# Prompt window attention reworked into 64-query half blocks with 192-column score strips

A Trainium2 kernel in Tile, reviewed for correctness before it was run.

## The reference

~~~python
import jax, jax.numpy as jnp
from jax import lax
import numpy as np
D_MODEL = 1024
BATCH = 1
SEQ = 1024
DEPTH = 1
DEC_BATCH = 8
DEC_SEQ = 8
PAST_LEN = 4096
PAGE_SIZE = 128
N_HEADS = 8
N_KV_HEADS = 2
HEAD_DIM = 64
GQA_GROUP = N_HEADS // N_KV_HEADS
WINDOW = 128
ATTN_WIDTH = N_HEADS * HEAD_DIM
KV_WIDTH = N_KV_HEADS * HEAD_DIM
SCALE = HEAD_DIM ** -0.5
HG_HEADS = 4
HG_DK = 128
HG_DV = 128
HG_KEY_WIDTH = HG_HEADS * HG_DK
HG_WIDTH = HG_HEADS * HG_DV
HG_CHUNK = 64
MIX_WIDTH = ATTN_WIDTH + HG_WIDTH
IN_SPLITS = [ATTN_WIDTH, KV_WIDTH, KV_WIDTH, HG_KEY_WIDTH, HG_KEY_WIDTH, HG_WIDTH, HG_WIDTH]
IN_WIDTH = sum(IN_SPLITS)
D_FF = 2816
EPS = 1e-6
kernel_name = "hymba_swa_sink_hgrn2_macaron_step"
def rms_norm(x, g):
    xf = x.astype(jnp.float32)
    y = xf * lax.rsqrt(jnp.mean(xf * xf, axis=-1, keepdims=True) + EPS)
    return (y * g.astype(jnp.float32)).astype(x.dtype)
def swiglu(x, w_gu, w_down):
    g, u = jnp.split(x @ w_gu, 2, axis=-1)
    return (jax.nn.silu(g) * u) @ w_down
def sink_probs(s, mask, sink):
    s = jnp.where(mask, s, -jnp.inf)
    sk = sink.astype(jnp.float32)[..., None, None]
    m = jnp.maximum(jnp.max(s, axis=-1, keepdims=True), sk)
    p = jnp.exp(s - m)
    den = jnp.sum(p, axis=-1, keepdims=True) + jnp.exp(sk - m)
    return p / den
def banded_window_attention(q, k, v, sinks):
    B, L = q.shape[:2]
    W = WINDOW
    nb = L // W
    qb = q.reshape(B, nb, W, N_KV_HEADS, GQA_GROUP, HEAD_DIM).astype(jnp.float32)
    def with_prev(a):
        a = a.reshape(B, nb, W, N_KV_HEADS, HEAD_DIM).astype(jnp.float32)
        prev = jnp.pad(a, ((0, 0), (1, 0), (0, 0), (0, 0), (0, 0)))[:, :-1]
        return jnp.concatenate([prev, a], axis=2)
    kk, vv = with_prev(k), with_prev(v)
    s = jnp.einsum('bnqhgd,bnkhd->bnhgqk', qb, kk) * SCALE
    qi = jnp.arange(W)[:, None]
    kj = jnp.arange(2 * W)[None, :]
    dist = qi + W - kj
    band = (dist >= 0) & (dist <= WINDOW)
    valid = (jnp.arange(nb)[:, None, None] > 0) | (kj >= W)[None]
    mask = band[None] & valid
    p = sink_probs(s, mask[:, None, None], sinks.reshape(N_KV_HEADS, GQA_GROUP))
    out = jnp.einsum('bnhgqk,bnkhd->bnqhgd', p, vv)
    keep = min(WINDOW, L)
    return out.reshape(B, L, ATTN_WIDTH).astype(q.dtype), k[:, L - keep:], v[:, L - keep:]
def cached_window_attention(q, k, v, sinks, k_buf, v_buf):
    Bd, Ld = q.shape[:2]
    Wb = k_buf.shape[1]
    kk = jnp.concatenate([k_buf.astype(k.dtype), k], axis=1)
    vv = jnp.concatenate([v_buf.astype(v.dtype), v], axis=1)
    s = jnp.einsum('bqhgd,bkhd->bhgqk', q.astype(jnp.float32), kk.astype(jnp.float32)) * SCALE
    dist = (Wb + jnp.arange(Ld))[:, None] - jnp.arange(Wb + Ld)[None, :]
    mask = (dist >= 0) & (dist <= WINDOW)
    p = sink_probs(s, mask, sinks.reshape(N_KV_HEADS, GQA_GROUP))
    out = jnp.einsum('bhgqk,bkhd->bqhgd', p, vv.astype(jnp.float32))
    return out.reshape(Bd, Ld, ATTN_WIDTH).astype(q.dtype), kk[:, Ld:], vv[:, Ld:]
def hgrn2_chunked(q, k, logf, v, s0):
    B, L = q.shape[:2]
    C = min(HG_CHUNK, L)
    n = -(-L // C)
    pad = n * C - L
    def prep(a):
        a = jnp.pad(a, ((0, 0), (0, pad), (0, 0), (0, 0)))
        return a.reshape(B, n, C, a.shape[2], a.shape[3]).transpose(1, 0, 3, 2, 4)
    qc, kc, gc, vc = prep(q), prep(k), prep(logf), prep(v)
    causal = jnp.tril(jnp.ones((C, C), dtype=bool))[:, :, None]
    def step(S, inp):
        qb, kb, gb, vb = inp
        G = jnp.cumsum(gb, axis=2)
        diff = G[:, :, :, None, :] - G[:, :, None, :, :]
        decay = jnp.exp(jnp.where(causal, diff, -jnp.inf))
        A = jnp.einsum('bhtk,bhsk,bhtsk->bhts', qb, kb, decay)
        o = jnp.einsum('bhts,bhsv->bhtv', A, vb) + jnp.einsum('bhtk,bhkv->bhtv', qb * jnp.exp(G), S)
        G_last = G[:, :, -1:, :]
        S = jnp.exp(G_last[:, :, 0, :])[..., None] * S + jnp.einsum(
            'bhsk,bhsv->bhkv', kb * jnp.exp(G_last - G), vb)
        return S, o
    S, o = lax.scan(step, s0, (qc, kc, gc, vc))
    o = o.transpose(1, 0, 3, 2, 4).reshape(B, n * C, q.shape[2], v.shape[3])[:, :L]
    return o, S
def setup_inputs(seed: int = 0) -> dict:
    key = jax.random.key(seed)
    ks = jax.random.split(key, 24)
    f32 = jnp.float32
    win_buf = min(WINDOW, PAST_LEN)
    def nrm(k, shape, scale):
        return jax.random.normal(k, shape, f32) * scale
    def gain(k, shape):
        return 1.0 + 0.02 * jax.random.normal(k, shape, f32)
    return {
        "x_prompt": nrm(ks[0], (BATCH, SEQ, D_MODEL), 1.0),
        "x_sample": nrm(ks[1], (DEC_BATCH, DEC_SEQ, D_MODEL), 1.0),
        "cache_k_win": nrm(ks[2], (DEPTH, DEC_BATCH, win_buf, N_KV_HEADS, HEAD_DIM), 1.0),
        "cache_v_win": nrm(ks[3], (DEPTH, DEC_BATCH, win_buf, N_KV_HEADS, HEAD_DIM), 1.0),
        "state_hgrn": nrm(ks[4], (DEPTH, DEC_BATCH, HG_HEADS, HG_DK, HG_DV), 0.5),
        "w_in": nrm(ks[5], (DEPTH, D_MODEL, IN_WIDTH), D_MODEL ** -0.5),
        "b_in": nrm(ks[6], (DEPTH, IN_WIDTH), 0.02),
        "attn_sinks": nrm(ks[7], (DEPTH, N_HEADS), 0.5),
        "attn_out_norm": gain(ks[8], (DEPTH, ATTN_WIDTH)),
        "hg_lb_logits": nrm(ks[9], (DEPTH + 1, HG_KEY_WIDTH), 0.1),
        "hg_out_norm": gain(ks[10], (DEPTH, HG_DV)),
        "w_out": nrm(ks[11], (DEPTH, MIX_WIDTH, D_MODEL), MIX_WIDTH ** -0.5),
        "ffn1_w_gu": nrm(ks[12], (DEPTH, D_MODEL, 2 * D_FF), D_MODEL ** -0.5),
        "ffn1_w_down": nrm(ks[13], (DEPTH, D_FF, D_MODEL), D_FF ** -0.5),
        "ffn2_w_gu": nrm(ks[14], (DEPTH, D_MODEL, 2 * D_FF), D_MODEL ** -0.5),
        "ffn2_w_down": nrm(ks[15], (DEPTH, D_FF, D_MODEL), D_FF ** -0.5),
        "norm_ffn1_pre": gain(ks[16], (DEPTH, D_MODEL)),
        "norm_ffn1_post": gain(ks[17], (DEPTH, D_MODEL)),
        "norm_mix_pre": gain(ks[18], (DEPTH, D_MODEL)),
        "norm_mix_post": gain(ks[19], (DEPTH, D_MODEL)),
        "norm_ffn2_pre": gain(ks[20], (DEPTH, D_MODEL)),
        "norm_ffn2_post": gain(ks[21], (DEPTH, D_MODEL)),
    }
def reference(x_prompt, x_sample, cache_k_win, cache_v_win, state_hgrn,
              w_in, b_in, attn_sinks, attn_out_norm, hg_lb_logits, hg_out_norm, w_out,
              ffn1_w_gu, ffn1_w_down, ffn2_w_gu, ffn2_w_down,
              norm_ffn1_pre, norm_ffn1_post, norm_mix_pre, norm_mix_post,
              norm_ffn2_pre, norm_ffn2_post):
    f32 = jnp.float32
    lb_all = jnp.cumsum(jax.nn.softmax(hg_lb_logits.astype(f32), axis=0), axis=0)
    def run_layer(x, l, attend, s0):
        B, L = x.shape[:2]
        x = x + 0.5 * rms_norm(swiglu(rms_norm(x, norm_ffn1_pre[l]), ffn1_w_gu[l], ffn1_w_down[l]),
                               norm_ffn1_post[l])
        h = rms_norm(x, norm_mix_pre[l])
        z = h @ w_in[l] + b_in[l]
        q, k, v, hq, hf, hi, hg = jnp.split(z, [int(c) for c in np.cumsum(IN_SPLITS)[:-1]], axis=-1)
        q = q.reshape(B, L, N_KV_HEADS, GQA_GROUP, HEAD_DIM)
        k = k.reshape(B, L, N_KV_HEADS, HEAD_DIM)
        v = v.reshape(B, L, N_KV_HEADS, HEAD_DIM)
        a, k_new, v_new = attend(q, k, v, attn_sinks[l])
        a = rms_norm(a, attn_out_norm[l])
        lb = lb_all[l].reshape(HG_HEADS, HG_DK)
        hq = jax.nn.silu(hq.reshape(B, L, HG_HEADS, HG_DK).astype(f32))
        f = lb + (1.0 - lb) * jax.nn.sigmoid(hf.reshape(B, L, HG_HEADS, HG_DK).astype(f32))
        o, S = hgrn2_chunked(hq, 1.0 - f, jnp.log(f),
                             hi.reshape(B, L, HG_HEADS, HG_DV).astype(f32), s0)
        o = rms_norm(o, hg_out_norm[l]) * jax.nn.silu(hg.reshape(B, L, HG_HEADS, HG_DV).astype(f32))
        o = o.reshape(B, L, HG_WIDTH).astype(x.dtype)
        mix = jnp.concatenate([a, o], axis=-1) @ w_out[l]
        x = x + rms_norm(mix, norm_mix_post[l])
        x = x + 0.5 * rms_norm(swiglu(rms_norm(x, norm_ffn2_pre[l]), ffn2_w_gu[l], ffn2_w_down[l]),
                               norm_ffn2_post[l])
        return x, k_new, v_new, S
    yp, ys = x_prompt, x_sample
    kp, vp, sp, kd, vd, sd = [], [], [], [], [], []
    for l in range(DEPTH):
        s0p = jnp.zeros((x_prompt.shape[0], HG_HEADS, HG_DK, HG_DV), f32)
        yp, k1, v1, s1 = run_layer(yp, l, banded_window_attention, s0p)
        kp.append(k1); vp.append(v1); sp.append(s1)
        def attend_cached(q, k, v, sinks, l=l):
            return cached_window_attention(q, k, v, sinks, cache_k_win[l], cache_v_win[l])
        ys, k2, v2, s2 = run_layer(ys, l, attend_cached, state_hgrn[l].astype(f32))
        kd.append(k2); vd.append(v2); sd.append(s2)
    return (yp, ys, jnp.stack(kp), jnp.stack(vp), jnp.stack(sp), jnp.stack(kd), jnp.stack(vd), jnp.stack(sd))
_drawn_inputs = setup_inputs
def setup_inputs(seed=0):
    import zlib
    import numpy as np
    out = dict(_drawn_inputs(seed))
    spreads = {}
    factors = {'attn_sinks': 8.0,
     'attn_out_norm': 18.904,
     'hg_out_norm': 26.673,
     'norm_ffn1_pre': 3.224,
     'norm_ffn1_post': 4.64,
     'norm_mix_post': 11.33,
     'norm_ffn2_pre': 20.51,
     'norm_ffn2_post': 34.126}
    for name, (base, spread) in spreads.items():
        noise = np.random.default_rng([zlib.crc32(name.encode()), seed]).standard_normal(out[name].shape)
        drawn = base * np.exp(spread * noise) if base else spread * noise
        out[name] = __import__('jax').numpy.asarray(drawn.astype(out[name].dtype))
    for name, factor in factors.items():
        out[name] = (out[name] * factor).astype(out[name].dtype)
    return out
~~~

## The kernel before

This version passed the check below.

Parts that the change does not touch are left out, as marked.

~~~python
from contextlib import ExitStack, nullcontext
import concourse.bass as bass
import concourse.tile as tile
from concourse import mybir
from concourse._compat import with_exitstack
from concourse.masks import make_identity
F32 = mybir.dt.float32
F32R = mybir.dt.float32r
I32 = mybir.dt.int32
U8 = mybir.dt.uint8
BF16 = mybir.dt.bfloat16
AF = mybir.ActivationFunctionType
ALU = mybir.AluOpType
PSUM = bass.MemoryType.PSUM
DRAM = bass.MemoryType.DRAM
P = 128
D = 1024
KC = D // P
DFF = 2816
NJ = DFF // P
NK = NJ // 2
WIDTH = [320, 384, 384]
BLK0 = [0, 2, 5]
NPB = [2, 3, 3]
NS = 64
EPS = 1e-6
NEG = -1e30
RS = -(3 / 256) ** (1 / 15)
MAGIC = -553590190
C_F1POST, C_MPRE, C_MPOST, C_F2PRE, C_F2POST, C_BIN, C_LB, C_HGN, C_AON = (
    0, 8, 16, 24, 32, 40, 62, 70, 71)
NROWS = 75
Z_K, Z_V, Z_HQ, Z_HF, Z_HI, Z_HG = 4, 5, 6, 10, 14, 18
LEVELS = [64, 32, 16, 8, 4, 2, 1]
NRAW = 3
WARM = 12
P1 = 1.0
@with_exitstack
def tile_step(ctx: ExitStack, tc: tile.TileContext, A: dict, O: list):
    nc = tc.nc
    V, S, G, PE = nc.vector, nc.scalar, nc.gpsimd, nc.tensor
    cp = ctx.enter_context(tc.tile_pool(name="cp", bufs=1))
    pp = ctx.enter_context(tc.tile_pool(name="pp", bufs=1))
    ps = ctx.enter_context(tc.tile_pool(name="ps", bufs=1, space=PSUM))
    dr = ctx.enter_context(tc.tile_pool(name="dr", bufs=1, space=DRAM))
    cnt = [0]
    def uid(s):
        cnt[0] += 1
        return f"{s}_{cnt[0]}"
    def mmbank(s="mm"):
        return ps.tile([P, 512], F32, tag="mm", bufs=4, name=uid(s))
    def axbank(s="ax"):
        return ps.tile([P, 512], F32, tag="ax", bufs=4, name=uid(s))
    def hslot(n):
        w = WIDTH[n]
        return pp.tile([P, 4, w], F32R, tag=f"h{w}", bufs=8 if w == 384 else 4, name=uid("h"))
    def big(dt=F32, shape=(P, 4, 384)):
        return pp.tile(list(shape), dt, tag="big", bufs=12, name=uid("big"))
    class Ahead:
        def __init__(self, loads, n=2):
            self.loads, self.ready, self.n = list(loads), [], n
        def fill(self, n=None):
            while self.loads and len(self.ready) < (self.n if n is None else n):
                self.ready.append(self.loads.pop(0)())
        def next(self):
            self.fill(1)
            t = self.ready.pop(0)
            self.fill()
            return t
    def rawslot(shape=(P, KC, P)):
        return pp.tile(list(shape), F32, tag="raw", bufs=NRAW, name=uid("raw"))
# ... lines 72 to 75 left out
        for name in list(streams):
            st = streams[name]
            st[2] += st[1]
            while st[2] >= 1.0:
                st[2] -= 1.0
                if next(st[0], "end") == "end":
                    del streams[name]
                    break
    def need(name):
        st = streams.pop(name, None)
        if st is not None:
            for _ in st[0]:
                pass
    mhalf = cp.tile([P, 8], F32, name="mhalf")
    V.memset(mhalf, -0.5)
    ident = cp.tile([P, P], F32, name="ident")
    make_identity(nc, ident)
    ones = cp.tile([P, P], F32, name="ones")
    V.memset(ones, 1.0)
    junk = cp.tile([P, 512], BF16, name="junk")
    omean = cp.tile([P, P], F32, name="omean")
    V.memset(omean, 1.0 / D)
    S.activation(junk[:, :P], ones, AF.Silu)
    cols = cp.tile([P, NROWS], F32, name="cols")
    f1pre = cp.tile([P, KC], F32, name="f1pre")
    halfpost = cp.tile([P, 16], F32, name="halfpost")
    sinkb = cp.tile([P, 8], F32, name="sinkb")
    amask = cp.tile([P, 256], F32, name="amask")
    smask = cp.tile([P, 136], F32, name="smask")
    ssink = cp.tile([P, 2], F32, name="ssink")
    seqm = cp.tile([NS, 4], F32, name="seqm")
    lmask = {h: cp.tile([P, 32], U8, name=f"lm{h}") for h in LEVELS[2:]}
    ident32 = cp.tile([P, 32], F32, name="ident32")
    lb = cp.tile([P, 4], F32, name="lb")
    omlb = cp.tile([P, 4], F32, name="omlb")
    def gains():
        nc.sync.dma_start(cols, A["cols"])
        V.tensor_scalar(halfpost[:, 0:8], cols[:, C_F1POST:C_F1POST + 8], 0.5, None, op0=ALU.mult)
        V.tensor_scalar(halfpost[:, 8:16], cols[:, C_F2POST:C_F2POST + 8], 0.5, None, op0=ALU.mult)
    def mix_consts():
        nc.sync.dma_start(sinkb, A["attn_sinks"].partition_broadcast(P))
        nc.sync.dma_start(ssink, A["sample_sinks"])
        V.memset(amask, 0.0)
        G.affine_select(amask, amask, pattern=[[1, 256]], compare_op=ALU.is_ge, fill=NEG,
                        base=0, channel_multiplier=-1)
        G.affine_select(amask, amask, pattern=[[-1, 256]], compare_op=ALU.is_ge, fill=NEG,
                        base=P, channel_multiplier=1)
        tmp = pp.tile([P, 8, P], I32, tag="big", bufs=12, name="mtmp")
        tf = pp.tile([P, 8, P], F32, tag="big", bufs=12, name="mtmpf")
        col, row, x = tmp[:, 0], tmp[:, 1], tmp[:, 2]
        G.iota(col, pattern=[[1, P]], base=0, channel_multiplier=0)
        G.iota(row, pattern=[[0, P]], base=0, channel_multiplier=1)
        s5 = tmp[:, 3, 0:32]
        V.tensor_scalar(s5, row[:, 0:32], 31, None, op0=ALU.bitwise_and)
        V.tensor_tensor(x[:, 0:32], col[:, 0:32], s5, op=ALU.bitwise_xor)
        V.tensor_copy(tf[:, 1, 0:32], s5)
        V.tensor_copy(tf[:, 1, 32:64], col[:, 0:32])
        V.tensor_tensor(tf[:, 0, 0:32], tf[:, 1, 32:64], tf[:, 1, 0:32], op=ALU.is_gt)
        V.tensor_tensor(ident32, tf[:, 1, 32:64], tf[:, 1, 0:32], op=ALU.is_equal)
        for i, h in enumerate(LEVELS[2:]):
            V.tensor_scalar(tmp[:, 3, 32:64], x[:, 0:32], 4 - i, None, op0=ALU.logical_shift_right)
            V.tensor_copy(tf[:, 1, 64:96], tmp[:, 3, 32:64])
            V.scalar_tensor_tensor(lmask[h], tf[:, 1, 64:96], 1.0, tf[:, 0, 0:32],
                                   op0=ALU.is_equal, op1=ALU.mult)
        V.tensor_scalar(tmp[:, 4, 64:65], row[:, 0:1], 3, 3, op0=ALU.logical_shift_right, op1=ALU.bitwise_and)
        V.tensor_copy(tf[:, 2, 64:65], tmp[:, 4, 64:65])
        V.tensor_copy(tf[:, 3], col)
        V.tensor_scalar(seqm, tf[:NS, 3, 0:4], tf[:NS, 2, 64:65], None, op0=ALU.is_equal)
        tm2 = pp.tile([P, 4, 136], I32, tag="big", bufs=12, name="mtmp2")
        tf2 = pp.tile([P, 4, 136], F32, tag="big", bufs=12, name="mtmpf2")
        G.iota(tm2[:, 0], pattern=[[1, 136]], base=0, channel_multiplier=0)
        V.tensor_copy(tf2[:, 0], tm2[:, 0])
        G.iota(tm2[:, 1, 0:1], pattern=[[0, 1]], base=0, channel_multiplier=1)
        V.tensor_scalar(tm2[:, 1, 1:2], tm2[:, 1, 0:1], 7, None, op0=ALU.bitwise_and)
        V.tensor_copy(tf2[:, 1, 0:1], tm2[:, 1, 1:2])
        V.tensor_scalar(tf2[:, 1, 1:2], tf2[:, 1, 0:1], 128.0, None, op0=ALU.add)
        V.tensor_scalar(tf2[:, 2], tf2[:, 0], tf2[:, 1, 0:1], NEG, op0=ALU.is_lt, op1=ALU.mult)
        V.tensor_scalar(tf2[:, 3], tf2[:, 0], tf2[:, 1, 1:2], NEG, op0=ALU.is_gt, op1=ALU.mult)
        V.tensor_tensor(smask, tf2[:, 2], tf2[:, 3], op=ALU.add)
        e = cp.tile([P, 3, 4], F32, name="lbe")
        l0, l1 = cols[:, C_LB:C_LB + 4], cols[:, C_LB + 4:C_LB + 8]
        V.tensor_tensor(e[:, 2], l0, l1, op=ALU.max)
        V.tensor_tensor(e[:, 0], l0, e[:, 2], op=ALU.subtract)
        V.tensor_tensor(e[:, 1], l1, e[:, 2], op=ALU.subtract)
        with tc.issue_after(f1.copied):
            S.activation(e[:, 0:2], e[:, 0:2], AF.Exp)
        V.tensor_tensor(e[:, 2], e[:, 0], e[:, 1], op=ALU.add)
        V.reciprocal(e[:, 2], e[:, 2])
        V.tensor_tensor(lb, e[:, 0], e[:, 2], op=ALU.mult)
        V.tensor_scalar(omlb, lb, -1.0, 1.0, op0=ALU.mult, op1=ALU.add)
    def rsqrt(y, x, wk):
        t, q = wk
        def square():
            if y.shape[-1] == 1:
# ... lines 170 to 181 left out
    def small():
        return pp.tile([P, 4, 8], F32, tag="small", bufs=10, name=uid("sm"))
    made = {}
    def split(hi, lo, src, lo_eng=None):
        made['S'] = S.copy(hi, src).ins
        (lo_eng or V).tensor_tensor(lo, src, hi.bitcast(F32), op=ALU.subtract)
    def load_w(src, pool, tag, bufs, shape=(P, KC, P)):
        raw = rawslot(shape)
        nc.sync.dma_start(raw, src)
        hi = pool.tile(list(shape), F32R, tag=tag, bufs=bufs, name=uid(tag + "h"))
        lo = pool.tile(list(shape), F32R, tag=tag, bufs=bufs, name=uid(tag + "l"))
# ... lines 193 to 196 left out
    def load_up(w, c0):
        return load_w(wsrc(w, c0), pp, "wsp", 8)
    def mm3(out, a, b, first, last, resume=False):
        PE.matmul(out, a[0], b[0], start=first, stop=False, skip_group_check=resume)
        PE.matmul(out, a[0], b[1], start=False, stop=False, skip_group_check=resume)
        return PE.matmul(out, a[1], b[0], start=False, stop=last, skip_group_check=resume).ins
    def hcol(h, k, w):
        return h[0][k // 4][:, k % 4, :w], h[1][k // 4][:, k % 4, :w]
    def proj(out, wt, h, w, ks=range(KC)):
        for k in ks:
            mm3(out, (wt[0][:, k, :], wt[1][:, k, :]), hcol(h, k, w), k == 0, k == KC - 1)
    def proj_tok(banks, wt, h, n, ks):
        for i, bank in enumerate(banks):
            r = rows_of(n, i)
            for k2, k in enumerate(ks):
                hh = hcol(h, k, WIDTH[n])
                mm3(bank[:r], (hh[0][:, i * P:i * P + r], hh[1][:, i * P:i * P + r]),
# ... lines 214 to 218 left out
    def tmp2(name, shape=(P, 512)):
        return pp.tile(list(shape), F32, tag="t2", bufs=8, name=uid(name))
    def mean_root(ss, dst=None):
        w = ss.shape[-1]
        bank = axbank("rb")
        y = tmp2("rt")[:, :w]
        x = bank[:, :w]
        made = PE.matmul(x, omean, ss, start=True, stop=True)
        t = tmp2("mt")[:, :w]
        V.tensor_scalar(y.bitcast(I32), x.bitcast(I32), -0.5, float(MAGIC), op0=ALU.mult, op1=ALU.add)
        S.activation(t, y, AF.Square)
# ... lines 230 to 232 left out
        V.tensor_tensor(t, x, t, op=ALU.mult)
        q = tmp2("mq")[:, :w]
        V.scalar_tensor_tensor(q, t, -40.0 / 3 * RS ** 6, t, op0=ALU.add, op1=ALU.mult)
        end = V.scalar_tensor_tensor(x if dst is None else dst, q, 80.0 * RS ** 12, y, op0=ALU.add, op1=ALU.mult)
        return made, x, end
    def sum_squares(E, ss, sq, d):
# ... lines 239 to 241 left out
    def bcast_steps(part, w, out, add=None):
        ss = tmp2("ss")
        for d in range(KC):
            if d == 0:
                S.activation(ss[:, :w], part(d), AF.Square)
                continue
            sq = tmp2("sq")
            S.activation(sq[:, :w], part(d), AF.Square)
            sum_squares(G if add else V, ss[:, :w], sq[:, :w], d)
            if d % 3 == 0 or add:
                yield
        yield
# ... lines 254 to 293 left out
    def row_rms(n, y, blocks, sm, dst=None):
# ... lines 295 to 308 left out
        rsqrt(sm[:, 1, b0:b1], sm[:, 0, b0:b1], (sm[:, 2, b0:b1], sm[:, 3, b0:b1]))
    def gain_row(ap, scale, hf):
        g = tmp2("gb")
        nc.scalar.dma_start(g, ap[0:1, hf * 512:hf * 512 + 512].partition_broadcast(P))
        if scale is not None:
            V.tensor_scalar(g, g, scale, None, op0=ALU.mult)
        return g
    def half_n(y, hf, sm, gpost, scale):
        for i in range(3):
            S.activation(junk, y[hf][:, i], AF.Square, scale=D ** -0.5,
# ... lines 319 to 343 left out
    def pre_n(n, y, gpre, h, dst):
# ... lines 345 to 362 left out
        for d in range(KC):
# ... lines 364 to 372 left out
            if d % 2:
                yield
    def factor(SF, m, src):
        new = (lambda: hslot(1)) if m in (1, 2, 4, 5) else (lambda: big(F32R))
        hi, lo = SF[m] = new(), new()
# ... lines 378 to 438 left out
    x1T = dr.tile([P, KC, WIDTH[0]], F32, name="x1T")
    x2T = dr.tile([P, KC, WIDTH[0]], F32, name="x2T")
    x1N = [dr.tile([384, D], F32, name=f"x1N{n}") for n in range(2)]
    x2N = [dr.tile([384, D], F32, name=f"x2N{n}") for n in range(2)]
# ... lines 443 to 471 left out
    def pre_first(x, gpre, h, raws, wts):
# ... lines 473 to 486 left out
        def weight(n, k, m, e="V"):
            if k == 0:
                tiles[n] = [pp.tile([P, KC, P], F32R, tag="wsp", bufs=8, name=uid("w")) for _ in range(2)]
# ... lines 490 to 553 left out
    CHAIN = {1: ("X", True, False), 6: ("X", False, False), 7: ("X", False, False), 4: ("X", False, True),
# ... lines 555 to 557 left out
    def make_ffn(wgu, wdn, h, tag):
        f = FFN()
        f.SF, f.ys, f.pool, f.root = {}, {}, None, None
        acts = dr.tile([P, NJ, WIDTH[0]], F32, name=f"act{tag}")
        FA = dr.tile([P, NK, 7, 384], F32, name=f"fa{tag}")
        FB = dr.tile([P, NK, 4, 512], F32, name=f"fb{tag}")
        FH = dr.tile([P, NK, 2, 512], F32, name=f"fh{tag}")
# ... lines 565 to 607 left out
        def factor(u, m):
# ... lines 609 to 626 left out
            if m in (1, 2, 3, 8):
                w = pp.tile([P, 2, 512], F32R, tag="wsp", bufs=8, name=uid("w"))
            else:
                w = f.pool.tile([P, 2, 512], F32R, tag="wf", bufs=4, name=uid("w"))
# ... lines 631 to 696 left out
        def in_place(m, k, t):
            if m in halves:
                hi = pp.tile([P, 512], F32R, tag="t2", bufs=8, name=uid("fh"))
# ... lines 700 to 714 left out
        AHEAD = 4
# ... lines 716 to 755 left out
        W, AC = {}, {}
        def kept_tile(i):
            return big(F32R) if i > 7 else hslot(1)
        def begin_down():
            W[0] = Ahead([lambda k=k, hf=hf: load_w(wdn[k * 256:(k + 1) * 256, hf * 512:hf * 512 + 512].rearrange(
                "(k p) m -> p k m", p=P), pp, "wsp", 8, (P, 2, 512)) for hf in range(2) for k in range(NK)])
            def act(k):
                t = kept_tile(k).rearrange("p (k l) w -> p k l w", k=2)[:, :, :, :WIDTH[0]]
                raw = f.pool.tile([P, 2, WIDTH[0]], F32, tag="wf", bufs=4, name=uid("ar"))
# ... lines 765 to 795 left out
        SLOT = {1: 0, 5: 1, 6: 2, 2: 3, 7: 4, 4: 5, 3: 6}
        GROUPS = [range(k, min(k + 2, NK)) for k in range(0, NK, 2)]
        def begin_pair(ms, inner):
            def weight(m, ks):
                n, k0 = len(ks), ks[0]
                if m in halves:
                    hi, lo = [pp.tile([P, 2, 512], F32R, tag="wsp", bufs=8, name=uid("w")) for _ in range(2)]
# ... lines 803 to 812 left out
                hi, lo = [pp.tile([P, 2, 512], F32R, tag="wsp", bufs=8, name=uid("w")) for _ in range(2)]
                split(hi[:, :n], lo[:, :n], raw[:, :n])
                return hi, lo
            def act(m, ks):
                n, k0 = len(ks), ks[0]
                t = hslot(1).rearrange("p (k l) w -> p k l w", k=2)
                if inner:
                    raw = f.pool.tile([P, 2, 384], F32, tag="wf", bufs=4, name=uid("ar"))
                else:
                    raw = pp.tile([P, 2, 384], F32, tag="h384", bufs=8, name=uid("ar"))
# ... lines 823 to 829 left out
        def put(m, i, bank):
# ... lines 831 to 848 left out
            else:
                add(y2[0])
        def pair(ms, inner=True, each=None, last=None, late=1):
            if ms not in W:
                begin_pair(ms, inner)
            for m in ms:
# ... lines 855 to 859 left out
                for gs in [GROUPS[g:g + 1] for g in range(cut)] + [GROUPS[cut:]]:
# ... lines 861 to 863 left out
                    ops, behind = [], None
                    for i, bank in enumerate(banks):
                        ts = slice(i * P, (i + 1) * P)
                        for g, ks in enumerate(gs):
                            if i == 0:
                                ops.append((W[ms].next(), AC[ms].next()))
                            wt, a = ops[g]
                            for k2, k in enumerate(ks):
                                with tc.issue_after(behind) if behind else nullcontext():
                                    mm = mm3(bank, (a[:, k2, 1, ts], a[:, k2, 0, ts]), (wt[0][:, k2], wt[1][:, k2]),
                                             k == 0, k == NK - 1)
                        behind = mm if end and each is not None and m == ms[-1] else None
                        if end:
                            put(m, i, bank)
                            if m == ms[-1] and each is not None:
                                each(i)
                    for _ in gs:
# ... lines 881 to 892 left out
    def mixing(tp, h):
        w_in, w_out = A["w_in"], A["w_out"][0]
        def t2(shape=(P, 512)):
            return tmp2("t2", shape)
        bhi = tp.tile([P, 512], F32, tag="bhi", name="bhi")
        nc.sync.dma_start(bhi, A["b_in"][0:1, 1792:2304].partition_broadcast(P))
        own = tp.tile([P, 4, 32], BF16, tag="own", name="own")
        of = tmp2("own", (P, 4, 32))
        G.memset(of, 1.0)
        G.affine_select(of, of, pattern=[[-8, 4], [1, 32]], compare_op=ALU.is_ge, fill=0.0, base=0,
                        channel_multiplier=0)
        G.affine_select(of, of, pattern=[[8, 4], [-1, 32]], compare_op=ALU.is_ge, fill=0.0, base=7,
                        channel_multiplier=0)
        G.tensor_copy(own, of)
        Z, KX, VN, MT, M = {}, {}, {}, {}, {}
        state = [None]
        def bias(c):
            return cols[:, C_BIN + c:C_BIN + c + 1]
        def col_tile(c):
            return load_up(w_in, c * P)
        def w_in_units(n):
# ... lines 914 to 916 left out
            def tr(c, dst):
# ... lines 918 to 921 left out
                proj(bank[:, :w], wt, h[n], w, range(4, 8))
                V.tensor_scalar(dst, bank[:, :w], bias(c), None, op0=ALU.add)
                tick()
            kx = KX[n] = tp.tile([P, 512], F32, tag="kx", bufs=2, name=uid("kx"))
            vn = VN[n] = tp.tile([P, 4, P], F32, tag="vn", bufs=2, name=uid("vn"))
            if n:
                q0 = P * NPB[n - 1]
                G.tensor_copy(kx[:, :P], KX[n - 1][:, q0:q0 + P])
                G.tensor_copy(vn[:, 0], VN[n - 1][:, NPB[n - 1]])
            tr(Z_K, kx[:, P:P + w])
            vt = t2()
            tr(Z_V, vt[:, :w])
            nb = (w + P - 1) // P
            z["q"] = big()
            tr(0, z["q"][:, 0, :w])
            bank = axbank("vT")
            for i in range(nb):
                r = rows_of(n, i)
                PE.transpose(bank[:r, i * P:(i + 1) * P], vt[:, i * P:i * P + r], ident)
            for i in range(nb):
                r = rows_of(n, i)
                S.copy(vn[:r, 1 + i], bank[:r, i * P:(i + 1) * P])
            for m in range(1, 4):
                tr(m, z["q"][:, m, :w])
# ... lines 946 to 954 left out
            V.tensor_scalar(zk[:, :, :w], zf[:, :, :w], -1.0, 1.0, op0=ALU.mult, op1=ALU.add)
            z["hq"] = big()
            for a in range(4):
                tr(Z_HQ + a, z["hq"][:, a, :w])
            S.activation(z["hq"][:, :, :w], z["hq"][:, :, :w], AF.Silu)
            hv = z["v"] = big(F32, (P, 3, 512))
            banks = [mmbank() for _ in range(nb)]
            for kk in range(4):
                wt = load_w(A["w_val"][kk].rearrange("p (k m) -> p k m", k=2), pp, "wsp", 8, (P, 2, 512))
                proj_tok(banks, wt, h[n], n, (2 * kk, 2 * kk + 1))
                tick()
                tick()
            for i in range(nb):
                r = rows_of(n, i)
                V.tensor_tensor(hv[:r, i], banks[i][:r], bhi[:r], op=ALU.add)
            z["g"] = big()
            for a in range(4):
                tr(Z_HG + a, z["g"][:, a, :w])
            S.activation(z["g"][:, :, :w], z["g"][:, :, :w], AF.Silu)
            V.tensor_scalar(z["g"][:, :, :w], z["g"][:, :, :w], cols[:, C_HGN:C_HGN + 1], None, op0=ALU.mult)
        def put_mix(n, half, sl, src):
            hi, lo = MT[n][0][half], MT[n][1][half]
            S.copy(hi[:, :, sl], src)
            V.tensor_tensor(lo[:, :, sl], src, hi[:, :, sl].bitcast(F32), op=ALU.subtract)
        def finish_attn(n, o, r, sl):
            sm = small()
            S.activation(junk[:r], o[:r], AF.Square, accum_out=sm[:r, 0, 0:1])
            V.tensor_scalar(sm[:r, 0, 0:1], sm[:r, 0, 0:1], 1.0 / 512, EPS, op0=ALU.mult, op1=ALU.add)
            rsqrt(sm[:r, 1, 0:1], sm[:r, 0, 0:1], (sm[:r, 2, 0:1], sm[:r, 3, 0:1]))
            V.tensor_scalar(o[:r], o[:r], sm[:r, 1, 0:1], None, op0=ALU.mult)
            yield
            yield
            b4 = axbank("oT").rearrange("p (c t) -> p c t", c=4)
            for c in range(4):
                PE.transpose(b4[:, c, :r], o[:r, c * P:(c + 1) * P], ident[:r, :r])
            m = t2((P, 4, P))
            V.tensor_tensor(m[:, :, :r], b4[:, :, :r],
                            cols[:, C_AON:C_AON + 4].unsqueeze(2).to_broadcast([P, 4, r]), op=ALU.mult)
            put_mix(n, 0, sl, m[:, :, :r])
            yield
        def attn_block(n, b):
            zq, kx, vn = Z[n]["q"], KX[n], VN[n]
            first = n == 0 and b == 0
            nk = 1 if first else 2
            k0 = P if first else b * P
            wk = nk * P
            mask = amask[:, P:] if first else amask
            sm, mx = small(), small()
            ob = None
            def of(x, pr):
                return x.rearrange("p (g r i) -> p g r i", g=2, r=2)[:, :, pr]
            for pr in range(2):
                pt, banks = [], [axbank("sc") for _ in range(2)]
                for i in range(2):
                    for g in range(2):
                        PE.matmul(banks[g][:, i * 256:i * 256 + wk],
                                  zq[64 * g:64 * g + 64, 2 * pr + i, b * P:(b + 1) * P],
                                  kx[64 * g:64 * g + 64, k0:k0 + wk], start=True, stop=True)
                for g in range(2):
                    p = t2((P, 2, 256))
                    pt.append(p)
                    for i in range(2):
                        hd = 4 * g + 2 * pr + i
                        V.tensor_tensor_reduce(out=p[:, i, :wk], in0=banks[g][:, i * 256:i * 256 + wk], in1=mask,
                                               op0=ALU.add, op1=ALU.max, scale=1.0, scalar=NEG,
                                               accum_out=mx[:, 0, hd:hd + 1])
                V.scalar_tensor_tensor(of(sm[:, 0], pr), of(mx[:, 0], pr), 0.125, of(sinkb, pr),
                                       op0=ALU.mult, op1=ALU.max)
                V.tensor_scalar(of(sm[:, 1], pr), of(sm[:, 0], pr), -1.0, None, op0=ALU.mult)
                for g in range(2):
                    for i in range(2):
                        hd = 4 * g + 2 * pr + i
                        S.activation(pt[g][:, i, :wk], pt[g][:, i, :wk], AF.Exp, bias=sm[:, 1, hd:hd + 1],
                                     scale=0.125, accum_out=mx[:, 1, hd:hd + 1])
                V.tensor_tensor(of(sm[:, 2], pr), of(sinkb, pr), of(sm[:, 0], pr), op=ALU.subtract)
                S.activation(of(sm[:, 2], pr), of(sm[:, 2], pr), AF.Exp)
                yield
                yield
                pT = []
                for g in range(2):
                    bank = axbank("pT")
                    for kb in range(nk):
                        for i in range(2):
                            PE.transpose(bank[:, (kb * 2 + i) * P:(kb * 2 + i + 1) * P],
                                         pt[g][:, i, kb * P:(kb + 1) * P], ident)
                    t = t2()
                    (S.copy if g else V.tensor_copy)(t[:, :2 * wk], bank[:, :2 * wk])
                    pT.append(t)
                yield
                if ob is None:
                    ob = axbank("pv")
                for kb in range(nk):
                    vb = b + kb + (1 if first else 0)
                    for g in range(2):
                        PE.matmul(ob[64 * g:64 * g + 64, pr * 256:pr * 256 + 256], vn[:, vb, 64 * g:64 * g + 64],
                                  pT[g][:, kb * 256:kb * 256 + 256], start=kb == 0, stop=kb == nk - 1)
                if pr:
                    yield
            V.tensor_tensor(mx[:, 2], mx[:, 1], sm[:, 2], op=ALU.add)
            V.reciprocal(mx[:, 3], mx[:, 2])
            of_ = t2()
            S.copy(of_, ob)
            yield
            tb = axbank("pvT")
            for m in range(4):
                PE.transpose(tb[:, m * P:(m + 1) * P], of_[:, m * P:(m + 1) * P], ident)
            o = t2()
            V.tensor_tensor(o.rearrange("p (g m d) -> p m g d", g=2, m=4),
                            tb.rearrange("p (m g d) -> p m g d", m=4, g=2),
                            mx[:, 3].rearrange("p (g m) -> p m g", g=2).unsqueeze(3).to_broadcast([P, 4, 2, 64]),
                            op=ALU.mult)
            yield from finish_attn(n, o, P, slice(b * P, (b + 1) * P))
        def intra(n, res):
            z, w, pw = Z[n], WIDTH[n], NPB[n] * P
            K, Q, f = [z[i] for i in ("k", "hq", "f")]
            pool_d = big()
            D = pool_d.rearrange("p a t -> p (a t)")
            At = big(F32, (P, 3, 4, P))
            G.memset(At, 0.0)
            C = tp.tile([P, 3, 4, 32], F32, tag="cm", bufs=1, name=uid("cm"))
            Ds, off = [f[:, :, :w]], 0
            for h in (1, 2, 4, 8, 16, 32, 64):
                nx = (w if h <= 4 else pw) // (2 * h)
                Dv = Ds[-1][:, :, :2 * nx].rearrange("p a (x e) -> p a x e", e=2)
                Ds.append(D[:, off:off + 4 * nx].rearrange("p (a x) -> p a x", a=4))
                G.tensor_tensor(Ds[-1], Dv[:, :, :, 0], Dv[:, :, :, 1], op=ALU.mult)
                off += 4 * nx
            def parts(h):
                return [(P, slice(0, 3))] if n else [(P, slice(0, 2))] + ([(NS, slice(2, 3))] if h <= 4 else [])
            def blocks(s, h):
                b5 = axbank(s)[:, :384].rearrange("p (b a t) -> p b a t", b=3, a=4)
                for r, bs in parts(h):
                    for b in range(bs.start, bs.stop):
                        for a in range(4):
                            for i in range(r // 32):
                                cs = slice(b * P + 32 * i, b * P + 32 * i + 32)
                                PE.matmul(b5[32 * i:32 * i + 32, b, a], K[:, a, cs], Q[:, a, cs],
                                          start=True, stop=True)
                return b5
            b5 = blocks("ld", 1)
            for r, bs in parts(1):
                V.tensor_tensor(C[:r, bs], b5[:r, bs], ident32[:r].unsqueeze(1).unsqueeze(1).to_broadcast(
                    [r, bs.stop - bs.start, 4, 32]), op=ALU.mult)
            V.tensor_tensor(Q[:, :, :w], Q[:, :, :w], f[:, :, :w], op=ALU.mult)
            yield
            for h in reversed(LEVELS):
                if h <= 16:
                    b5 = blocks("lv", h)
                    for r, bs in parts(h):
                        nb = 4 * (bs.stop - bs.start)
                        V.copy_predicated(C[:r, bs].rearrange("p b a t -> p (b a) t"),
                                          lmask[h][:r].unsqueeze(1).to_broadcast([r, nb, 32]),
                                          b5[:r, bs].rearrange("p b a t -> p (b a) t"))
                        if (r, h) in ((NS, 4), (P, 16)):
                            for i in range(r // 32):
                                ds = slice(32 * i, 32 * i + 32)
                                G.tensor_copy(At[ds, bs, :, ds], C[ds, bs])
                else:
                    per = 3 if h == 32 else 2
                    for b0 in range(0, NPB[n], per):
                        bs = range(b0, min(b0 + per, NPB[n]))
                        b4 = axbank(f"l{h}")[:, :per * 4 * h].rearrange("p (b a t) -> p b a t", b=per, a=4)
                        for b in bs:
                            for a in range(4):
                                for c in range(0, P, 2 * h):
                                    t = b * P + c
                                    PE.matmul(b4[c:c + h, b - b0, a], K[:, a, t:t + h],
                                              Q[:, a, t + h:t + 2 * h], start=True, stop=True)
                        for c in range(0, P, 2 * h):
                            S.copy(At[c:c + h, b0:bs[-1] + 1, :, c + h:c + 2 * h], b4[c:c + h, :len(bs)])
                cols = w if h <= 4 else pw
                nx = cols // (2 * h)
                Qv, Kv = [t[:, :, :cols].rearrange("p a (x u) -> p a x u", u=2 * h) for t in (Q, K)]
                Dv = Ds.pop(0)[:, :, :2 * nx].rearrange("p a (x e) -> p a x e", e=2)
                V.tensor_tensor(Qv[:, :, :, h:], Qv[:, :, :, h:], Dv[:, :, :, 0:1].to_broadcast([P, 4, nx, h]),
                                op=ALU.mult)
                for xs in [slice(0, 1), slice(1, nx)] if h == 64 else [slice(0, nx)]:
                    G.tensor_tensor(Kv[:, :, xs, :h], Kv[:, :, xs, :h],
                                    Dv[:, :, xs, 1:2].to_broadcast([P, 4, xs.stop - xs.start, h]), op=ALU.mult)
# ... lines 1134 to 1137 left out
        def finish_hgrn(n, bank, r, c0):
            sm = small()
            o = t2((P, 4, P))
            b4 = bank.rearrange("p (a t) -> p a t", a=4)
            for a in range(4):
                S.activation(o[:r, a], b4[:r, a], AF.Square, accum_out=sm[:r, 0, a:a + 1])
            V.tensor_scalar(sm[:r, 0, :4], sm[:r, 0, :4], 1.0 / P, EPS, op0=ALU.mult, op1=ALU.add)
            rsqrt(sm[:r, 1, :4], sm[:r, 0, :4], (sm[:r, 2, :4], sm[:r, 3, :4]))
            V.tensor_tensor(o[:r], b4[:r], sm[:r, 1, :4].unsqueeze(2).to_broadcast([r, 4, P]), op=ALU.mult)
            yield
            yield
            tb = axbank("hT").rearrange("p (a t) -> p a t", a=4)
            for a in range(4):
                PE.transpose(tb[:, a, :r], o[:r, a], ident[:r, :r])
            m = t2((P, 4, P))
            V.tensor_tensor(m[:, :, :r], tb[:, :, :r], Z[n]["g"][:, :, c0:c0 + r], op=ALU.mult)
            put_mix(n, 1, slice(c0, c0 + r), m[:, :, :r])
            yield
        def hgrn_block(n, b):
            z = Z[n]
            c0 = b * P
            first = state[0] is None
            if first:
                state[0] = tp.tile([P, 4, P], F32, tag="st", name="st")
            st = state[0]
            At, Q, K, D = [M[n][i] for i in ("At", "Q", "K", "D")]
            cs = slice(c0, c0 + P)
            tb = axbank("kT").rearrange("p (a t) -> p a t", a=4)
            for a in range(4):
                PE.transpose(tb[:, a], K[:, a, cs], ident)
            kn = t2((P, 4, P))
            S.copy(kn, tb)
            yield
            if b == 0:
                yield
            ob = axbank("av")
            for a in range(4):
                PE.matmul(ob[:, a * P:(a + 1) * P], At[:, b, a], z["v"][:, b, a * P:(a + 1) * P],
                          start=True, stop=first)
                if not first:
                    PE.matmul(ob[:, a * P:(a + 1) * P], Q[:, a, cs], st[:, a], start=False, stop=True)
            yield
            ub = axbank("u").rearrange("p (a t) -> p a t", a=4)
            for a in range(4):
                PE.matmul(ub[:, a], kn[:, a], z["v"][:, b, a * P:(a + 1) * P], start=True, stop=True)
            if first:
                V.tensor_copy(st, ub)
            else:
                for a in range(4):
                    V.scalar_tensor_tensor(st[:, a], st[:, a], D[:, a, b:b + 1], ub[:, a],
                                           op0=ALU.mult, op1=ALU.add)
            yield from finish_hgrn(n, ob, P, c0)
        def sample_attn():
            n = 0
            zq, kx, vn = Z[n]["q"], KX[n], VN[n]
            def cached(src, hb):
                t = tmp2("kv", (P, 4, P))
                nc.sync.dma_start(t, A[src][0, 4 * hb:4 * hb + 4].rearrange("b w g d -> w b (g d)"))
                return t
            vsc = dr.tile([NS, P], F32, name="vsc")
# ... lines 1198 to 1211 left out
            osc = dr.tile([4, P, 64], F32, name="osc")
# ... lines 1213 to 1368 left out
    RM = [0.97, 0.92, 1.2]
    RA0, RA1, RB0, RB1 = 1.2, 0.75, 0.6, 0.8
    HEAD1, HEAD2 = 9, (5, 14, 22)
    PA, PB, PC = (1, 6, 2), (5, 3), (7, 4)
    def units(k0):
        return [(k + h * NK, k >= k0) for k in [*range(k0, NK), *range(k0)] for h in range(2)]
    first = [k + h * NK for k in range(HEAD1) for h in range(2)]
    XAT = first[3], first[4]
# ... lines 1377 to 1406 left out
    with tc.tile_pool(name="f1", bufs=1) as tp:
# ... lines 1408 to 1434 left out
    with tc.tile_pool(name="mx", bufs=1) as tp:
# ... lines 1436 to 1498 left out
    with tc.tile_pool(name="f2", bufs=1) as tp:
# ... lines 1500 to 1514 left out
_OUTS = [(768, 1024), (128, 8, 320), (128, 128), (128, 128), (1, 1, 4, 128, 128),
         (8, 120, 128), (8, 120, 128), (1, 8, 4, 128, 128), (128, 64), (64, 128)]
def _laid_out(inputs):
# ... lines 1518 to 1530 left out
    out.update(
# ... lines 1532 to 1540 left out
        sample_sinks=np.tile(np.repeat(a["attn_sinks"].reshape(2, 4).T, 8, axis=0), (4, 1)),
# ... lines 1542 to 1551 left out
def kernel(**inputs):
# ... lines 1553 to 1557 left out
    for name, a in _laid_out(inputs).items():
        arrays[f"in_{name}_dram"] = a
        A[name] = nc.dram_tensor(f"in_{name}_dram", a.shape, mybir.dt.from_np(a.dtype), kind="ExternalInput").ap()
    for i, shape in enumerate(_OUTS):
        O.append(nc.dram_tensor(f"out_{i}_dram", shape, F32, kind="ExternalOutput").ap())
# ... lines 1563 to 1567 left out
~~~

## The change

Each 128-query block of the prompt attention is split into two 64-query halves, because a half can reach only 192 of the 256 window columns. Scores, mask, softmax and exponentials then run on 192 columns instead of 256. Probabilities are transposed by half into two banks, with the 64-key blocks packed at partitions 0 or 64 so that the value matmuls can run as 64-row tiles, each row tile into a bank of its own. The two partial sums are added on the way into `of_`, and the first block skips the key blocks that lie before the sequence.

~~~diff
--- before.py
+++ after.py
@@ -33,8 +33,9 @@
 Z_K, Z_V, Z_HQ, Z_HF, Z_HI, Z_HG = 4, 5, 6, 10, 14, 18
 LEVELS = [64, 32, 16, 8, 4, 2, 1]
 NRAW = 3
 WARM = 12
+PLACE = ((0, 0, 1), (1, 0, 0))
 P1 = 1.0
 @with_exitstack
 def tile_step(ctx: ExitStack, tc: tile.TileContext, A: dict, O: list):
     nc = tc.nc
@@ -99,9 +100,9 @@
     cols = cp.tile([P, NROWS], F32, name="cols")
     f1pre = cp.tile([P, KC], F32, name="f1pre")
     halfpost = cp.tile([P, 16], F32, name="halfpost")
     sinkb = cp.tile([P, 8], F32, name="sinkb")
-    amask = cp.tile([P, 256], F32, name="amask")
+    amask = cp.tile([P, 192], F32, name="amask")
     smask = cp.tile([P, 136], F32, name="smask")
     ssink = cp.tile([P, 2], F32, name="ssink")
     seqm = cp.tile([NS, 4], F32, name="seqm")
     lmask = {h: cp.tile([P, 32], U8, name=f"lm{h}") for h in LEVELS[2:]}
@@ -114,13 +115,16 @@
         V.tensor_scalar(halfpost[:, 8:16], cols[:, C_F2POST:C_F2POST + 8], 0.5, None, op0=ALU.mult)
     def mix_consts():
         nc.sync.dma_start(sinkb, A["attn_sinks"].partition_broadcast(P))
         nc.sync.dma_start(ssink, A["sample_sinks"])
-        V.memset(amask, 0.0)
-        G.affine_select(amask, amask, pattern=[[1, 256]], compare_op=ALU.is_ge, fill=NEG,
+        band = tmp2("band", (P, 256))
+        V.memset(band, 0.0)
+        G.affine_select(band, band, pattern=[[1, 256]], compare_op=ALU.is_ge, fill=NEG,
                         base=0, channel_multiplier=-1)
-        G.affine_select(amask, amask, pattern=[[-1, 256]], compare_op=ALU.is_ge, fill=NEG,
+        G.affine_select(band, band, pattern=[[-1, 256]], compare_op=ALU.is_ge, fill=NEG,
                         base=P, channel_multiplier=1)
+        V.tensor_copy(amask[0:64], band[0:64, 0:192])
+        V.tensor_copy(amask[64:P], band[64:P, 64:256])
         tmp = pp.tile([P, 8, P], I32, tag="big", bufs=12, name="mtmp")
         tf = pp.tile([P, 8, P], F32, tag="big", bufs=12, name="mtmpf")
         col, row, x = tmp[:, 0], tmp[:, 1], tmp[:, 2]
         G.iota(col, pattern=[[1, P]], base=0, channel_multiplier=0)
@@ -994,67 +998,88 @@
             yield
         def attn_block(n, b):
             zq, kx, vn = Z[n]["q"], KX[n], VN[n]
             first = n == 0 and b == 0
-            nk = 1 if first else 2
-            k0 = P if first else b * P
-            wk = nk * P
-            mask = amask[:, P:] if first else amask
             sm, mx = small(), small()
-            ob = None
+            of_ = t2()
+            halves = (0, 1)
             def of(x, pr):
                 return x.rearrange("p (g r i) -> p g r i", g=2, r=2)[:, :, pr]
+            def cols_of(hq):
+                return slice((128, 64)[hq] if first else 0, 192)
+            def rows(par):
+                return slice(64 * par, 64 * par + 64)
             for pr in range(2):
-                pt, banks = [], [axbank("sc") for _ in range(2)]
+                pt, banks = [], [axbank("sc")[:, :384].rearrange("p (i c) -> p i c", i=2) for _ in range(2)]
                 for i in range(2):
-                    for g in range(2):
-                        PE.matmul(banks[g][:, i * 256:i * 256 + wk],
-                                  zq[64 * g:64 * g + 64, 2 * pr + i, b * P:(b + 1) * P],
-                                  kx[64 * g:64 * g + 64, k0:k0 + wk], start=True, stop=True)
+                    for hq in halves:
+                        cs = cols_of(hq)
+                        k0 = b * P + 64 * hq
+                        for g in range(2):
+                            PE.matmul(banks[g][rows(hq), i, cs],
+                                      zq[rows(g), 2 * pr + i, b * P + 64 * hq:b * P + 64 * hq + 64],
+                                      kx[rows(g), k0 + cs.start:k0 + cs.stop], start=True, stop=True)
+                parts = [(rows(hq), cols_of(hq)) for hq in halves] if first else [(slice(0, P), slice(0, 192))]
                 for g in range(2):
-                    p = t2((P, 2, 256))
-                    pt.append(p)
+                    pad = t2()
+                    p = pad[:, 64:448].rearrange("p (i c) -> p i c", i=2)
+                    pt.append((p, pad))
+                    G.memset(pad[rows(0), 448:], 0.0)
+                    G.memset(pad[rows(1), :64], 0.0)
                     for i in range(2):
                         hd = 4 * g + 2 * pr + i
-                        V.tensor_tensor_reduce(out=p[:, i, :wk], in0=banks[g][:, i * 256:i * 256 + wk], in1=mask,
-                                               op0=ALU.add, op1=ALU.max, scale=1.0, scalar=NEG,
-                                               accum_out=mx[:, 0, hd:hd + 1])
+                        for rs, cs in parts:
+                            V.tensor_tensor_reduce(out=p[rs, i, cs], in0=banks[g][rs, i, cs], in1=amask[rs, cs],
+                                                   op0=ALU.add, op1=ALU.max, scale=1.0, scalar=NEG,
+                                                   accum_out=mx[rs, 0, hd:hd + 1])
                 V.scalar_tensor_tensor(of(sm[:, 0], pr), of(mx[:, 0], pr), 0.125, of(sinkb, pr),
                                        op0=ALU.mult, op1=ALU.max)
                 V.tensor_scalar(of(sm[:, 1], pr), of(sm[:, 0], pr), -1.0, None, op0=ALU.mult)
                 for g in range(2):
                     for i in range(2):
                         hd = 4 * g + 2 * pr + i
-                        S.activation(pt[g][:, i, :wk], pt[g][:, i, :wk], AF.Exp, bias=sm[:, 1, hd:hd + 1],
-                                     scale=0.125, accum_out=mx[:, 1, hd:hd + 1])
+                        for rs, cs in parts:
+                            S.activation(pt[g][0][rs, i, cs], pt[g][0][rs, i, cs], AF.Exp, bias=sm[rs, 1, hd:hd + 1],
+                                         scale=0.125, accum_out=mx[rs, 1, hd:hd + 1])
                 V.tensor_tensor(of(sm[:, 2], pr), of(sinkb, pr), of(sm[:, 0], pr), op=ALU.subtract)
                 S.activation(of(sm[:, 2], pr), of(sm[:, 2], pr), AF.Exp)
                 yield
                 yield
-                pT = []
+                pT, tb2 = [], [axbank("pT").rearrange("p (g i s q) -> p g i s q", g=2, i=2, s=2) for _ in range(2)]
                 for g in range(2):
-                    bank = axbank("pT")
-                    for kb in range(nk):
-                        for i in range(2):
-                            PE.transpose(bank[:, (kb * 2 + i) * P:(kb * 2 + i + 1) * P],
-                                         pt[g][:, i, kb * P:(kb + 1) * P], ident)
-                    t = t2()
-                    (S.copy if g else V.tensor_copy)(t[:, :2 * wk], bank[:, :2 * wk])
+                    for i in range(2):
+                        for slot, at in ((0, (0, 64)), (1, (128, -64))):
+                            for hq in halves:
+                                if not first or at[hq] >= cols_of(hq).start:
+                                    c = 64 + 192 * i + at[hq]
+                                    PE.transpose(tb2[hq][:, g, i, slot], pt[g][1][rows(hq), c:c + P],
+                                                 ident[rows(hq), rows(hq)])
+                for hq in halves:
+                    t = t2((P, 2, 2, 2, 64))
+                    (S.copy if hq else V.tensor_copy)(t, tb2[hq])
                     pT.append(t)
                 yield
-                if ob is None:
-                    ob = axbank("pv")
-                for kb in range(nk):
-                    vb = b + kb + (1 if first else 0)
+                ob = [axbank("pv")[:, :256].rearrange("p (i h q) -> p i h q", i=2, h=2) for _ in range(2)]
+                for turn in (((0, 0), (0, 1)), ((0, 2), (1, 0)), ((1, 1), (1, 2))):
                     for g in range(2):
-                        PE.matmul(ob[64 * g:64 * g + 64, pr * 256:pr * 256 + 256], vn[:, vb, 64 * g:64 * g + 64],
-                                  pT[g][:, kb * 256:kb * 256 + 256], start=kb == 0, stop=kb == nk - 1)
+                        for par, (hq, blk) in enumerate(turn):
+                            if 64 * blk >= cols_of(hq).start:
+                                alone = (hq, blk) in ((0, 1), (1, 1))
+                                PE.matmul(ob[par][rows(g), :, hq], vn[rows(par), b + (blk + hq) // 2, rows(g)],
+                                          pT[hq][rows(par), g, :, PLACE[hq][blk]],
+                                          start=alone or first or blk == 0, stop=alone or blk == 2)
+                src = of_[:, pr * 256:pr * 256 + 256].rearrange("p (i h q) -> p i h q", i=2, h=2)
+                if first:
+                    S.copy(src[:, :, 0], ob[0][:, :, 0])
+                    V.tensor_copy(src[:, :, 1], ob[0][:, :, 1])
+                    V.tensor_tensor(src[:, :, 1], ob[1][:, :, 1], src[:, :, 1], op=ALU.add)
+                else:
+                    S.copy(src, ob[0])
+                    V.tensor_tensor(src, ob[1], src, op=ALU.add)
                 if pr:
                     yield
             V.tensor_tensor(mx[:, 2], mx[:, 1], sm[:, 2], op=ALU.add)
             V.reciprocal(mx[:, 3], mx[:, 2])
-            of_ = t2()
-            S.copy(of_, ob)
             yield
             tb = axbank("pvT")
             for m in range(4):
                 PE.transpose(tb[:, m * P:(m + 1) * P], of_[:, m * P:(m + 1) * P], ident)
~~~

## The check

The check is the build for the chip, then a run in the instruction-level simulator with its race detector on. The run must end, and the outputs must be finite and agree with the reference within bounds. The ways it can end:

A. it passes
B. a data race: two accesses to the same memory (SBUF, PSUM or DRAM) that nothing orders, a PSUM bank conflict among them
C. a semaphore race: a wait that different increments can meet, or an increment or clear that is not ordered with a wait and can change what the wait sees
D. deadlock or hang: instructions wait on each other for ever, whether the build finds the cycle, the simulator stops, or the run times out
E. NaN or inf turns up in an output or on the way
F. wrong values: finite, but they differ from the reference by more than the check allows
G. a read of memory that was never written or still holds another tile's data, or an access out of bounds
H. the build refuses the kernel: no space, an operand or instruction that the hardware rules do not allow, or a check of the builder such as low-precision accumulation
I. the chip stops the program with an error

## The review, before the run

**Band and mask.** Query `qi` sees `kj` in [qi, qi+128]. Rows 0..63 therefore need columns 0..191 and rows 64..127 need 64..255, which is what the two copies into `amask` take. `band` is fully written before it is read. Safe.

**Scores.** `k0 = b*P + 64*hq` matches the strip. The largest `kx` column is 256+64+192 = 512, which fits. In the first block both halves start at column 128, so the unwritten `kx[:, :P]` is not read. Row tile `g` writes only `banks[g]`, so different row tiles never share a bank. This follows the collision rule in the Trainium skill, "PSUM — Partial Sum Buffer". Safe.

**Value matmuls.** `(blk + hq) // 2` and the position in `turn` give the right `vn` block and partition half for all six pairs. `PLACE` agrees with the transposes:
- hq 0 has blocks 0 and 1 in slot 0 and block 2 in slot 1, lower half.
- hq 1 has blocks 1 and 2 in slot 0 and block 0 in slot 1, upper half.

In `ob[0]`, (0,0) opens and (0,2) closes before (1,1) starts. In `ob[1]`, (0,1) is complete before (1,0) opens, and (1,2) closes it. No start clears an open group's bits. In the first block every matmul that runs has start and stop set. Safe.

**Evacuation into `of_`.** In the first block `ob[1][:, :, 0]` is never written, and the `if first` branch avoids it. Each `tensor_tensor` has one PSUM input. Safe.

**Slots.** `sc`, `pT` and `pv` banks are all consumed before the next yield, so the four `ax` banks are under less pressure than before. `of_` now lives across the `pr=1` yields, so this stream keeps about three of the eight `t2` slots instead of two. Other streams also use that tag, so a slot cycle is possible but unlikely.

**Padding around the probabilities.** This is the place that deserves the least trust. `pad` is 512 wide; strip `i=0` is columns 64..255 and `i=1` is 256..447. Every transpose takes 128 columns from `c = 64 + 192*i + at[hq]`, so slot 1 overhangs its strip by 64 columns. The memsets cover only the outer ends: `pad[rows(0), 448:]` and `pad[rows(1), :64]`. The inner overhang relies on the neighbouring strip being written.

In a normal block it is. For hq 0, i 0, slot 1, the read is 192..319, and 256..319 is the start of strip 1. For hq 1, i 1, slot 1, the read is 192..319, all written.

In the first block, `cols_of(0)` is `slice(128, 192)`. On partitions 0..63, `tensor_tensor_reduce` and the Exp write only columns 192..255 and 384..447, and the memset adds 448..511. The guard `at[hq] >= cols_of(hq).start` lets slot 1 through for hq 0 (128 >= 128). With i 0, c = 192, so the transpose reads `pad[0:64, 192:320]`. Columns 256..319 have no writer in this tile. The eight `t2` slots were used throughout the first FFN with widths of 320 and more, so those bytes still hold an earlier tile's data.

**Copy out of the transposes.** There is a second hole in the same block. hq 0 skips slot 0 (0 < 128) and hq 1 skips slot 1 (-64 < 64). Yet `(S.copy if hq else V.tensor_copy)(t, tb2[hq])` copies the whole bank. Half of each `pT` bank is unwritten by this tile. The old code limited the copy to `2 * wk`.

Neither set of stale values reaches a value matmul, because only written slots and halves are consumed, so the arithmetic would come out right. The reads themselves are illegal, and the simulator refuses bytes of an earlier tile. The transpose is reached first.

Other operand rules look met: partition starts of 0 or 64, `ident[rows(hq), rows(hq)]` on the same rows as its input, fp32 throughout.

Chances: A 4%, B 1%, C 0.5%, D 3%, E 4%, F 1%, G 83%, H 3%, I 0.5%.

Forecast: G

## The result

The version read memory that it had not written, or went out of bounds.

~~~text
RuntimeError: Attempt to read data for psum tensor pT_1077_7491 (id: 164) accessed memory that's potentially conflicting with
  - rb_854_6063 (line 54, id: 127)
  - sc_1062_7305 (line 54, id: 161)
~~~

## The repair

A later version passed the same check. Against the failing version:

~~~diff
--- before.py
+++ after.py
@@ -1049,19 +1049,20 @@
                     for i in range(2):
                         for slot, at in ((0, (0, 64)), (1, (128, -64))):
                             for hq in halves:
                                 if not first or at[hq] >= cols_of(hq).start:
                                     c = 64 + 192 * i + at[hq]
                                     PE.transpose(tb2[hq][:, g, i, slot], pt[g][1][rows(hq), c:c + P],
                                                  ident[rows(hq), rows(hq)])
                 for hq in halves:
                     t = t2((P, 2, 2, 2, 64))
-                    (S.copy if hq else V.tensor_copy)(t, tb2[hq])
+                    ss = slice(1 - hq, 2 - hq) if first else slice(0, 2)
+                    (S.copy if hq else V.tensor_copy)(t[:, :, :, ss], tb2[hq][:, :, :, ss])
                     pT.append(t)
                 yield
                 ob = [axbank("pv")[:, :256].rearrange("p (i h q) -> p i h q", i=2, h=2) for _ in range(2)]
                 for turn in (((0, 0), (0, 1)), ((0, 2), (1, 0)), ((1, 1), (1, 2))):
                     for g in range(2):
                         for par, (hq, blk) in enumerate(turn):
                             if 64 * blk >= cols_of(hq).start:
                                 alone = (hq, blk) in ((0, 1), (1, 1))
                                 PE.matmul(ob[par][rows(g), :, hq], vn[rows(par), b + (blk + hq) // 2, rows(g)],
~~~

## Why

**The fault.** In the first prompt block (`first = n == 0 and b == 0`) half of each transpose bank is not written, yet the copy out reads all of it.

The banks are viewed as `p (g i s q)`, with g, i and s of size 2 and q of size 64, so 512 fp32 columns each. The guard is `if not first or at[hq] >= cols_of(hq).start:`, with `at` equal to `(0, 64)` for slot 0 and `(128, -64)` for slot 1. In the first block `cols_of(0).start` is 128 and `cols_of(1).start` is 64.

| half | slot 0 | slot 1 |
|---|---|---|
| hq 0 | 0 < 128, skipped | 128 >= 128, written |
| hq 1 | 64 >= 64, written | -64 < 64, skipped |

Each bank therefore gets four transposes of 64 columns, 256 of its 512. Then `(S.copy if hq else V.tensor_copy)(t, tb2[hq])` reads all 512. The other 256 columns still hold whatever earlier tiles left in that bank. The code before the change avoided this by copying `[:, :2 * wk]`, which is 256 columns in the first block.

**How the message follows.** It names a read of a PSUM tensor `pT_…` that meets bytes of `rb_…` and `sc_…`. Both names come from `axbank`: `rb` in `mean_root` and `sc` for the scores. They share the tag `ax` with `pT`. The score tile writes only strips of its bank, so older `rb` bytes can survive beside it. Two earlier owners in one read fit this.

**The repair.** `ss = slice(1 - hq, 2 - hq) if first else slice(0, 2)` picks slot 1 for hq 0 and slot 0 for hq 1, exactly the slots the guard lets through. Both sides of the copy are then cut to `[:, :, :, ss]`.

This is a cure, because the stale bytes of the two banks are no longer read. The slots of `t` that now stay unwritten have no reader. In the first block the value matmuls run only for (0,2), (1,1) and (1,2), and `PLACE` sends these to slot 1 of hq 0 and slot 0 of hq 1. Other blocks copy both slots as before. The repair's diff has no other changed line.

**What has nothing to do with it.** The mask, the scores, `turn`, `PLACE`, the start and stop flags and the evacuation into `of_` are unchanged in the passing version.

The padding is unchanged too. In the first block the hq 0, i 0, slot 1 transpose reads `pad[0:64, 192:320]`. On those partitions no line writes columns 256..319 of that tile. The junk goes only to partitions 64..127 of that slot, and the matmul for (0,2) reads partitions 0..63. The passing version still makes this read, so the check did not refuse it.

**Not settled.** The message does not say which of the two banks, or which `pr` trip, raised it; both banks have the hole. Why the simulator accepted the read of `pad` is not shown. Clearing those 64 columns in the first block would close that hole as well (not run).

## On a chip

By the code no wrong value should result: the extra columns are copied into `t` and no value matmul reads them, so only the checker objects. The skill's PSUM page says that bytes a matmul does not write keep their old data and stay readable by VectorE and ScalarE. No chip run is shown.

## The review in hindsight

The letter was right, and the failing line was named. The deciding step was to list which slots the guard skips in the first block and set that against the copy: "Yet `(S.copy if hq else V.tensor_copy)(t, tb2[hq])` copies the whole bank." The comparison with the old `2 * wk` bound confirmed it, and the remark that no value matmul uses the stale bytes also holds.

The flaw is in the order of the two suspicions. The review gave least trust to the padding and ended that argument with "The transpose is reached first." The tool stopped at a read of the `pT` bank instead, and the passing version keeps the padding and its transpose unchanged. The arithmetic about `pad` columns 256..319 is correct. What was taken for granted is that the simulator would refuse that read because the bytes "still hold an earlier tile's data". No line in the code above settles how the check treats them.

## What to carry to other kernels

When a change lets a boundary case skip some writes into a bank, list the columns written in that case and compare them with every read of the bank, the evacuating copy included. A copy of a whole tile is a read of all of it, even if later code uses only the good half. When a rewrite drops a bound such as `2 * wk` from a copy, find what takes its place. Give the copy the same condition as the writes that feed it.
